# A change to a kernel

A Trainium2 kernel in raw Bass. Each change is traced through the code before it is run; then its result is given, and at the end why.

## The inputs

From the reference program:

~~~python
D_MODEL = 1024
BATCH = 1
SEQ = 512
DEPTH = 1
DEC_BATCH = 8
DEC_SEQ = 8
PAST_LEN = 4096
PAGE_SIZE = 128
CONV_CH = D_MODEL // 2
CONV_WIDTH = 31
N_HEADS = 8
HEAD_DIM = (D_MODEL // 2) // N_HEADS
ATT_W = N_HEADS * HEAD_DIM
N_IDX_HEADS = 8
IDX_DIM = 64
IDX_TOPK_MAX = 256
Q_BLOCK = 128
N_GROUPS = 4
EXPERTS_PER_GROUP = 8
N_EXPERTS = N_GROUPS * EXPERTS_PER_GROUP
TOP_K_IN_GROUP = 2
D_EXPERT = D_MODEL // 4
PLE_DIM = 256
LN_EPS = 1e-5
DEEPNORM_ALPHA = (2.0 * DEPTH) ** 0.25
DEEPNORM_BETA = (8.0 * DEPTH) ** -0.25
IDX_SCALE = (N_IDX_HEADS * IDX_DIM) ** -0.5
IN_SIZES = (CONV_CH, CONV_CH, ATT_W, ATT_W, ATT_W, N_IDX_HEADS * IDX_DIM, IDX_DIM, N_IDX_HEADS, D_MODEL, D_MODEL)
IN_COLS = sum(IN_SIZES)
IN_SPLITS = tuple(int(c) for c in np.cumsum(IN_SIZES)[:-1])
kernel_name = 'hybrid_conv_dsa_hmoe_deepnorm_step'
~~~

The reference program's inputs, by name, type and shape:

~~~text
x_prompt: float32 [1, 512, 1024]
x_sample: float32 [8, 8, 1024]
cache_k: float32 [1, 320, 128, 8, 64]
cache_v: float32 [1, 320, 128, 8, 64]
cache_kidx: float32 [1, 320, 128, 64]
state_conv: float32 [1, 8, 30, 512]
page_table: int32 [8, 32]
p_prompt: float32 [1, 1, 512, 256]
p_sample: float32 [1, 8, 8, 256]
ln0_g: float32 [1024]
ln0_b: float32 [1024]
w_in: float32 [1, 1024, 5192]
b_gate: float32 [1, 2048]
conv_w: float32 [1, 31, 512]
conv_b: float32 [1, 512]
lnc_g: float32 [1, 512]
lnc_b: float32 [1, 512]
w_conv_out: float32 [1, 512, 1024]
w_attn_out: float32 [1, 512, 1024]
w_o: float32 [1, 1024, 1024]
ln1_g: float32 [1, 1024]
ln1_b: float32 [1, 1024]
w_rg: float32 [1, 1024, 4]
b_rg: float32 [1, 4]
w_re: float32 [1, 1024, 32]
b_re: float32 [1, 32]
w_eg: float32 [1, 32, 1024, 256]
w_eu: float32 [1, 32, 1024, 256]
w_ed: float32 [1, 32, 256, 1024]
w_pg: float32 [1, 1024, 1024]
w_pp: float32 [1, 256, 1024]
ln2_g: float32 [1, 1024]
ln2_b: float32 [1, 1024]
~~~

## The kernel

This version passes the check below. Parts that the changes do not touch are left out, as marked.

~~~python
from contextlib import ExitStack
import numpy as np
import concourse.bass as bass
from concourse import mybir
F32 = mybir.dt.float32
I32 = mybir.dt.int32
U32 = mybir.dt.uint32
ALU = mybir.AluOpType
ACT = mybir.ActivationFunctionType
AX = mybir.AxisListType
P = 128
D = 1024
KC = D // P
NP = 512
NB, NQ = 8, 8
NS = NB * NQ
N = NP + NS
HN = N // 2
PT = NP // P
TILES = [(t * P, P) for t in range(PT)] + [(NP, NS)]
NT = len(TILES)
H, HD = 8, 64
CC = H * HD // P
CW = 31
PRE = CW - 1
PAGES, PG, NPOOL = 32, 128, 320
# ... lines 27 to 35 left out
GQ = 4
NGR = NS // GQ
# ... lines 38 to 45 left out
C_A, C_B, C_Q, C_K, C_V, C_QI, C_KI, C_GC, C_GA = 0, 512, 1024, 1536, 2048, 2560, 3072, 3144, 4168
GW = 256
WSLOTS = 3
RING = 4
TR = 4
KXS = 6
KXP = 8
BLK = 32
NSLOT = 6
NVISIT = (2 * N + NE * (BLK - 1)) // BLK
NBLK = -(-NVISIT // 2)
NLIST = 2 * NBLK
# ... lines 58 to 66 left out
def constants():
# ... lines 68 to 91 left out
    at, col, parts = 0, {}, []
    for k, v in c.items():
        col[k] = (at, v.shape[1])
        at += v.shape[1]
        parts.append(v.astype(np.float32))
    return np.ascontiguousarray(np.concatenate(parts, 1)), col
CONST, CCOL = constants()
UNITS = PT * H
# ... lines 100 to 105 stand in the diff
    wide = {"bP": 3.9, "bS": 3.9, "aP": 3.9, "aS": 3.9, "kP": 3.9, "kS": 3.9, "vS": 3.5, "qP": 3.9, "qS": 3.9, "ktok": 1.1, "qtok": 0.7, "v": 3.5, "gcP": 3.9, "gcS": 3.9, "gaP": 3.9, "gaS": 3.9, "cbP": 2.1, "cbS": 2.1, "abP": 3.6, "oT": 0.5, "abS": 1.9, "abT": 0.4,
            "cv": 0.6, "croot": 0.0, "cn": 0.7, "ncS": 0.6, "ncP": 0.6}
    if kind == "pi":
        return 0.13 * (a[0] + 1)
    if kind == "qk":
        return 0.1 + 0.15 * (a[0] // H + 1)
    if kind == "pt":
        return 0.1 + 0.14 * (a[0] // H + 1)
    if kind == "pv":
        return 0.3 + 0.28 * (a[0] // H + 1)
    return wide[kind]
def prompt_jobs():
    jobs = [("ncS",), ("ncP",)] + [("pi", t, h) for t in range(1, PT) for h in range(H)]
    for u in range(0, UNITS + 4, 2):
        jobs += [("qk", u), ("qk", u + 1)] if u < UNITS else []
        jobs += [("pv", u - 4)] if u >= 4 else []
# ... lines 122 to 128 stand in the diff
    jobs += [(kind, g, c) for g in range(4) for c in range(2) for kind in ("gaP", "gaS")]
    return jobs
def sample_jobs():
    def keys(g):
        return [("KQ" if g >= BY_VECTOR else "T", g, j) for j in range(GQ)] if g < NGR else []
    jobs = keys(0)
    for g in range(NGR):
        turned = keys(g + 1)
        jobs += [("QK", g), ("EX", g), ("PT", g)] + turned[:2] + [("PV", g)] + turned[2:] + [("OS", g)]
    return jobs
def columns(kind):
    if kind == "abP":
        return 0, NP
    return (0, HN) if kind[2] == "P" else (HN, HN)
TENSOR = {"T": 1.2, "KQ": 0.0, "QK": 3.2, "EX": 0.0, "PT": 0.8, "PV": 3.1, "OS": 1.0}
SCALAR = {"ncS": 0.7, "ncP": 0.7, "gcP": 0.5, "gcS": 0.5, "gaP": 0.5, "gaS": 0.5, "cv": 0.7, "cn": 4.2, "pv": 0.3, "cbP": 0.5, "cbS": 0.5, "abP": 0.7, "oT": 0.4, "abS": 0.4, "abT": 0.4,
          "T": 1.15, "EX": 1.9, "PT": 0.5, "croot": 1.5}
VECTOR = {"cstat": 1.2, "cnorm": 0.8, "csilu": 0.8, "cbP": 0.45, "cbS": 0.45, "abP": 1.5, "abT": 0.9, "osum": 0.8, "max": 1.1, "sum": 0.2, "om": 0.8, "KQ": 2.3, "weigh": 0.5, "conv": 1.03, "bias": 0.4}
ENDING = [("abP", 0, 0), ("oT",), ("abP", 0, 1), ("abS", 0), ("abP", 1, 0), ("abT", 0), ("abP", 1, 1),
          ("abP", 2, 0), ("abS", 1), ("abP", 2, 1), ("abT", 1), ("abP", 3, 0), ("abP", 3, 1)]
def merged(lead, rng):
    streams = {"sample": sample_jobs(), "prompt": prompt_jobs(), "branch": branch_jobs()}
    jobs, vector_order, ring, slots = [], [], [], []
    pe, act, dve, pool = 0.0, 0.0, 6.0, 0.5
    pe_end, act_end, dve_end, landed = {}, {}, {}, {}
    waiting = [("conv", c, w) for c in range(PCONV, CC) for w in range(CW)]
    def width(job):
        return (job[1] if job[0] in ("pi", "round") else job[1] // H) + 1
    def vector_time(job):
        return {"pi": 0.15 + 0.15 * width(job), "unit": 0.45 + 0.14 * width(job), "round": 0.3 + 0.27 * width(job)}.get(job[0], VECTOR.get(job[0], 0.0))
    def aside():
        nonlocal dve
        vector_order.append(waiting.pop(0))
        dve += vector_time(vector_order[-1])
    def vector(job, ready):
        nonlocal dve
        while waiting and dve + vector_time(waiting[0]) <= ready + 0.4:
            aside()
        dve = max(dve, ready) + vector_time(job)
        vector_order.append(job)
        dve_end[job] = dve
    def settle(last):
        while any(last(job) for job in waiting):
            aside()
    def pending(last):
        return sum(vector_time(j) for j in waiting[:max([n + 1 for n, j in enumerate(waiting) if last(j)], default=0)])
# ... lines 175 to 183 stand in the diff
        if kind not in MICRO and len(ring) >= RING:
            t = max(t, act_end[ring[-RING]])
        if kind in ("T", "KQ"):
            t = max(t, landed[("T",) + a])
        elif kind == "QK":
            keys = dve_end[("KQ", a[0], GQ - 1)] if a[0] >= BY_VECTOR else act_end[("T", a[0], GQ - 1)]
            t = max(t, keys, dve_end.get(("om", a[0] - 1), 0.0))
        elif kind == "PT":
            t = max(t, act_end[("EX", a[0])])
        elif kind == "PV":
            t = max(t, act_end[("PT", a[0])], landed[job])
        elif kind == "OS":
            t = max(t, dve_end[("om", a[0])])
        elif kind == "qk":
            wait = pending(lambda j: j[0] == "bias" and j[1] <= a[0] // H)
            t = max(t, dve + wait - 1.0) if wait else t
        elif kind == "pt":
            t = max(t, dve_end[("weigh", a[0])])
        elif kind == "pv":
            t = max(t, act_end[("pt", a[0] + 1)])
        elif kind == "cv" and a[0] == 0:
            t = max(t, dve + pending(lambda j: j[0] == "conv"))
        elif kind == "cn":
            t = max(t, dve_end[("cnorm", a[0])])
        elif job == ("cbP", 0, 0):
            t = max(t, dve_end[("csilu", NT - 1)])
        elif job == ("gaP", 0, 0):
            t = max(t, pe_end.get(("qk", UNITS - 1), 1e9))
        elif job == ("abP", 0, 0):
            t = max(t, act_end[("pv", UNITS - 2)])
        elif kind == "oT":
            t = max(t, dve_end[("osum", 0)])
        elif kind == "abS":
            t = max(t, act_end[("oT",)])
        elif kind == "abT":
            t = max(t, act_end[("abS", a[0])])
        return t
    def blocked(job):
        if job[0] not in ("pi", "qk", "cbP", "cbS", "abP") or len(slots) < TR:
            return False
        old, following = slots[-TR], slots[1 - TR]
        if job[0] in ("cbP", "cbS", "abP") and following[0] == "qk" and ("weigh", following[1]) not in dve_end:
            return True
        return old[0] == "qk" and ("pt", old[1]) not in pe_end
    def scalar(ready, took):
        nonlocal act
        act = max(act, ready) + took
        return act
    def put(job):
        nonlocal pe
        kind, a = job[0], job[1:]
        jobs.append(job)
        if kind == "KQ":
            vector(job, start(job))
            return
        if kind == "oT":
            vector(("osum", 0), pe_end[("OS", NGR - 1)])
        pe = pe_end[job] = start(job) + (1.6 if kind == "QK" and a[0] >= BY_VECTOR else TENSOR[kind] if kind in TENSOR else cost(job))
        if kind not in MICRO:
            ring.append(job)
        ready = pe
        if kind in ("pi", "qk", "cbP", "cbS", "abP", "abT"):
            if len(slots) >= 4:
                old = slots[-4]
                ready = max(ready, pe_end[("pt", old[1])] if old[0] == "qk" and ("pt", old[1]) in pe_end else dve_end.get(old, 0.0))
            slots.append(job)
        if kind in ("pi", "qk", "pt"):
            act_end[job] = scalar(ready, 0.2 + 0.12 * width(job))
        elif kind == "EX":
            act_end[job] = scalar(dve_end[("max", a[0])], SCALAR[kind])
        elif kind == "croot":
            act_end[job] = scalar(dve_end[("cstat", a[0])], SCALAR[kind])
        elif kind in SCALAR:
            act_end[job] = scalar(ready, SCALAR[kind])
        done = act_end.get(job, pe)
        if kind == "pi":
            vector(job, done)
            if a[1] == H - 1:
                waiting.extend([("round", a[0], r) for r in range(TOPP // 8)] + [("bias", a[0])])
        elif kind == "qk":
            u = a[0]
            settle(lambda j: j[0] == "bias" and j[1] <= u // H)
            vector(("unit", u), done)
            for v in [u - 1] * (u > 0) + [u] * (u == UNITS - 1):
                vector(("weigh", v), scalar(dve_end[("unit", v)], 0.6))
        elif kind in ("cv", "croot", "cn"):
            settle(lambda j: j[0] == "conv")
            vector(({"cv": "cstat", "croot": "cnorm", "cn": "csilu"}[kind], a[0]), done)
        elif kind in ("cbP", "cbS", "abP", "abT"):
            vector(job, done)
        elif kind in ("QK", "PT", "PV"):
            ready = {"QK": pe, "PT": act_end.get(("EX", a[0])), "PV": pe}[kind]
            vector(({"QK": "max", "PT": "sum", "PV": "om"}[kind], a[0]), ready)
        if kind in ("QK", "PV") and a[0] + 1 < NGR:
# ... lines 278 to 280 left out
    while any(streams.values()):
        half = bool(jobs) and jobs[-1][0] == "qk" and jobs[-1][1] % 2 == 0
        if streams["prompt"] and blocked(streams["prompt"][0]):
            turn = streams["prompt"].index(("pt", slots[-TR][1]))
            kept = [job for job in streams["prompt"][:turn] if job[0] == "qk"]
            streams["prompt"][:turn + 1] = [job for job in streams["prompt"][:turn + 1] if job[0] != "qk"] + kept
        free = [k for k in streams if streams[k] and not blocked(streams[k][0])]
        if half and "prompt" in free:
            pick = "prompt"
        else:
            pick = min(free, key=lambda k: start(streams[k][0]) + lead[k] + rng.uniform(0, 1))
        put(streams[pick].pop(0))
    for job in ENDING:
        put(job)
    return dve, jobs, vector_order + waiting
def interleaved():
    best = None
    for seed in range(240):
        rng = np.random.RandomState(seed)
        lead = {k: rng.uniform(-1, 1) for k in ("sample", "prompt", "branch")}
        plan = merged(lead, rng)
        best = plan if best is None or plan[0] < best[0] else best
    return best[1:]
ATTENTION, VJOBS = interleaved()
WO_ORDER = (0, 3, 1, 2)
def schedule():
    jobs = []
    jobs += [("vec",)]
    def turned(i, *pages):
# ... lines 310 to 320 left out
        for kind in "ba":
            for c in range(2):
                jobs += [(kind + "P", g, c), (kind + "S", g, c)]
    for kind in "kq":
        for g in range(2):
            for c in range(2):
                jobs += [(kind + "P", g, c), (kind + "S", g, c)]
    jobs += [("ktok", t) for t in range(NT)] + [("qtok",)]
# ... lines 329 to 335 stand in the diff
    for t in range(NT):
        steps = [("wo", g, t) for g in WO_ORDER] if t < PT else [("woS", i) for i in range(2)]
# ... lines 338 to 347 left out
JOBS = schedule()
RINGED = [j for j in JOBS if j[0] not in MICRO]
NUM = {j: n for n, j in enumerate(RINGED)}
# ... lines 351 to 363 left out
LATE = {j: n for n, j in enumerate(j for j in TJOBS if j[0] in ("wo", "woS", "pg", "pgS", "pp"))}
# ... lines 365 to 369 left out
WGROUPS = ([(C_KI, 72, ("kw", PT), ("kw", PT - 1)), (C_QI, GW, ("qiS", 0), ("qiP", 0, 1)), (C_QI + GW, GW, ("qiT", 0), ("qiP", 1, 1))]
# ... lines 371 to 373 left out
           + [(g * GW, GW, ("cbP", g, 0), ("cbS", g, 1), "w_conv_out") for g in range(4)]
           + [(g * GW, 2 * GW, ("abP", g, 0), ("abP", g + 1, 1), "w_attn_out") for g in (0, 2)]
           + [(g * GW, GW, ("wo", g, 0), ("woS", WO_ORDER.index(g) // 2), "w_o") for g in range(3)]
# ... lines 377 to 382 stand in the diff
for _n, _g in enumerate(WGROUPS):
    _kind = _g[2][0]
    GROUP_OF[{"kw": ("ki",), "qiT": ("qi", 1)}.get(_kind, (_kind.rstrip("PS"),) + _g[2][1:2])] = _n
WKINDS = ("qiP", "kiP", "kw", "bP", "bS", "aP", "aS", "kP", "kS", "qP", "qS", "v", "gcP", "gcS", "gaP", "gaS",
          "cbP", "cbS", "abP", "abS", "wo", "pg", "pp")
def group_of(job):
    kind = job[0]
    if kind in ("kiP", "kw"):
        return GROUP_OF[("ki",)]
    if kind in ("abP", "abS"):
        return GROUP_OF[("ab", job[1] // 2 * 2 if kind == "abP" else 2 * job[1])]
    return GROUP_OF[(kind.rstrip("PS"), job[1])]
CHUNKS = [(0, 80), (80, 160), (160, 224), (224, TOPS)]
# ... lines 396 to 402 stand in the diff
    _due += cost(_j) / _pace
    _take = min(int(_due), PCONV * CW - _n)
    PRODUCTS[_j] = range(_n, _n + _take)
# ... lines 406 to 412 stand in the diff
    before = {n: [] for n in range(len(WGROUPS))}
    place = {j: i for i, j in enumerate(JOBS)}
    n = WSLOTS
# ... lines 416 to 422 stand in the diff
QUERIES_BEFORE = query_loads()
def hold(eng, passed, signal, value):
    eng.wait_ge(signal, value)
    eng.sem_inc(passed, 1)
def program(nc, I, O, S):
    ctx = ExitStack()
    with ctx:
# ... lines 430 to 447 left out
        def sem(name):
            return ctx.enter_context(nc.semaphore(name))
# ... lines 450 to 457 left out
        gate = take(NT, 2)
        ht_at = top[0]
        hT = take(KC, N)
        wring = take(WSLOTS, KC, GW)
# ... lines 462 to 510 left out
        ptm = take(3, P)
# ... lines 512 to 524 left out
        newsel = view(work_at, (NQ, TOPS))
        pbias = [None] + [view(x_at + KC * N + at, (w,)) for at, w in ((0, 2 * P), (2 * P, 3 * P), (5 * P, 4 * P))]
        lst = view(rel_at, (8, TOPS))
# ... lines 528 to 533 stand in the diff
        hot_at = ki_at + 5 * (CLEN + PRE)
        assert hot_at + PAGES * 80 <= q_at
        gaT = view(q_at, (KC, N))
        assert q_at + 2 * CC * N <= q_at + KC * N
        oT = view(q_at + 2 * CC * N + NT * H * HD, (CC, N))
# ... lines 539 to 544 left out
        def region(at, end):
            at = [at]
            def get(*shape):
# ... lines 548 to 562 left out
        def wide_slot(i):
            return wring[:, i].rearrange("p k c -> p (k c)").rearrange("p (k c) -> p k c", k=CC)
# ... lines 565 to 600 left out
        slots = rd(2, NT).bitcast(I32)
# ... lines 602 to 612 left out
        def handed(job, width, rows):
            if job in LATE:
                half = LATE[job] % (2 * TR)
                return tbuf[0:rows, half // 2, half % 2 * GW:half % 2 * GW + width]
            return tbuf[0:rows, TNUM[job] % TR, 0:width]
        PS = [ctx.enter_context(nc.psum_tensor(f"ps{i}", [P, 512], F32)) for i in range(8)]
# ... lines 619 to 629 left out
        w_in_ = [sem(f"w_in{i}") for i in range(WSLOTS)]
        full = sem("full")
# ... lines 632 to 659 left out
        cnorm_ready = sem("cnorm_ready")
        csilu_ready = sem("csilu_ready")
        idx_ready = sem("idx_ready")
        k_in = [sem(f"k_in{j}") for j in range(GQ)]
        v_in = [sem(f"v_in{j}") for j in range(GQ)]
        q_out = sem("q_out")
        qb_in = [sem(f"qb_in{j}") for j in range(GQ)]
        kq_mul = sem("kq_mul")
        kq_done = sem("kq_done")
        ps_clear = sem("ps_clear")
# ... lines 670 to 674 left out
        pv_done = sem("pv_done")
# ... lines 676 to 718 left out
        def _(sp):
# ... lines 720 to 724 left out
            def load_x(i):
                t = LN_ORDER[i]
                at, rows = TILES[t]
                src = I["x_prompt"][at:at + rows, :] if t < PT else I["x_sample"]
# ... lines 729 to 735 stand in the diff
                elif WGROUPS[n][4] == "w_pg":
# ... lines 737 to 744 stand in the diff
            sp.wait_ge(w_in_[WSLOTS - 1], 16)
            load_x(1)
            sp.dma_start(pti, I["pt_rows"]).then_inc(table_in, 16)
            for i, t in enumerate(LN_ORDER):
# ... lines 749 to 754 left out
            def load_queries(k):
                n = BY_VECTOR * GQ + k
                if k == 0:
                    sp.wait_ge(q_out, 16)
                    sp.wait_ge(lg_full, BY_VECTOR)
                if k >= GQ:
                    sp.wait_ge(kq_mul, k - GQ + 1)
                sp.dma_start(qb[:, k % GQ, :], S["q"][n:n + 1, :].to_broadcast([P, H * HD])).then_inc(qb_in[k % GQ], 16)
            for n in range(WSLOTS, len(WGROUPS)):
                for k in QUERIES_BEFORE[n]:
                    load_queries(k)
                if WGROUPS[n][2] == ("wo", 0, 0):
                    sp.wait_ge(full, after("cbS", 3, 1))
                    sp.dma_start(ptok, I["p_prompt"].rearrange("(t p) c -> p t c", p=P)).then_inc(p_in, 16)
                    sp.dma_start(ptoks[0:NS], I["p_sample"]).then_inc(p_in, 16)
                if WGROUPS[n][2] == ("wo", 1, 0):
                    sp.wait_ge(pv_done, NGR)
# ... lines 772 to 776 left out
                if WGROUPS[n][2] == ("pg", 0, 0):
                    sp.wait_ge(taken, TAKEN_AT[("abP", 3, 1)])
# ... lines 779 to 793 left out
                    sp.wait_ge(full, after("woS", 1))
# ... lines 795 to 821 left out
        def _(pl):
            nc.gpsimd.memset(bias, 0.0).then_inc(vpad_ready, 1)
            nc.gpsimd.memset(qz, 0.0).then_inc(qz_clear, 1)
            pl.wait_ge(pages_in, 16)
            src = I["cache_kidx"].rearrange("a (j r) d -> (a j) (r d)", j=KXP)
            for i in range(2):
                for j in range(KXP):
                    m = i * KXP + j
                    if i == 0:
                        nc.gpsimd.tensor_scalar(kxi[:, :, j], pgi, KXP, j, ALU.mult, ALU.add).then_inc(kxi_ready, 1)
                        pl.wait_ge(kxi_ready, j + 1)
                    if m >= KXS:
                        o = m - KXS
                        pl.wait_ge(full, after("kxT", o // KXP, o % KXP, 1))
# ... lines 836 to 838 left out
            pl.wait_ge(full, after("sc", 1, 3, 3))
            nc.gpsimd.memset(gluP[:, :, 0:PRE], 0.0).then_inc(glu_ready, 1)
            pl.wait_ge(glu_ready, 1)
            def gated(c):
                pl.wait_ge(drained, after("aS", c // 2, c % 2))
# ... lines 844 to 847 left out
                pl.wait_ge(glu_ready, 1 + 3 * c + 2)
                nc.gpsimd.tensor_copy(gluS[:, c, :, PRE:], gs[:, c, :].rearrange("p (b q) -> p b q", b=NB)).then_inc(glu_ready, 1)
            def physical_rows(i):
# ... lines 851 to 853 left out
                pl.wait_ge(page_ready, i + 1)
                n = 5 * i
                nc.gpsimd.tensor_tensor(hot, hot, ptf.unsqueeze(2).to_broadcast([P, PAGES, w]), ALU.mult).then_inc(hot_step, 1)
                half = PAGES // 2
                for j in range(4):
                    pl.wait_ge(hot_step, n + 1 + j)
                    nc.gpsimd.tensor_tensor(hot[:, 0:half], hot[:, 0:half], hot[:, half:2 * half], ALU.add).then_inc(hot_step, 1)
                    half //= 2
                pl.wait_ge(hot_step, n + 5)
                nc.gpsimd.tensor_tensor(lst[:, 2, c0:c1], hot[:, 0], hot[:, 1], ALU.add).then_inc(row_ready, 1)
            def conv(c):
                a = acc[:, c % 2]
                for w in range(1, CW):
# ... lines 867 to 871 left out
                    pl.wait_ge(prod_ready, c * CW + w + 1)
                    if w > 1:
                        pl.wait_ge(conv_add, k)
                    if w < CW - 1:
                        nc.gpsimd.tensor_tensor(a[:, 0:CLEN], a[:, 0:CLEN], p[:, 0:CLEN], ALU.add).then_inc(conv_add, 1)
                    else:
                        sample = [v[:, PRE + NP:].rearrange("p (b r) -> p b r", b=NB)[:, :, 0:NQ] for v in (a, p)]
# ... lines 879 to 889 left out
            pl.wait_ge(conv_ready, PCONV)
            pl.wait_ge(conv_add, PCONV * (CW - 1))
            pl.wait_ge(drained, after("offs"))
# ... lines 893 to 899 stand in the diff
            for g in range(NGR):
                if 0 < g <= BY_VECTOR:
                    pl.wait_ge(lg_full, g)
                for j in range(GQ):
# ... lines 904 to 912 stand in the diff
                    pl.wait_ge(y_full, q - NSLOT + 1)
                elif q == 0:
                    pl.wait_ge(first_in, 16)
                pl.indirect_dma_start(eset[q % NSLOT], None, I["w_ex"],
                                      bass.IndirectOffsetOnAxis(ap=widx[:, q:q + 1], axis=0),
                                      bounds_check=NE * P - 1, oob_is_err=False).then_inc(expert_in[q % NSLOT], 16)
            def gather(p):
                if p >= XR:
                    pl.wait_ge(xt_full, p - XR + 1)
# ... lines 922 to 924 left out
            def scatter(q):
                pl.wait_ge(y_act, q + 1)
# ... lines 927 to 929 left out
            pl.wait_ge(wr_in, 48)
            pl.wait_ge(full, after("pT", NT - 1))
            nc.gpsimd.memset(xg[:, 0:XEARLY], 0.0).then_inc(xg_clear, 1)
            pl.wait_ge(xg_clear, 1)
            pl.wait_ge(table_ready, 1)
            for q in range(3):
                load_expert(q)
            pl.wait_ge(glist_ready, 1)
            pl.wait_ge(x1_out, 16 * NT)
            for p in range(XEARLY):
                gather(p)
            pl.wait_ge(full, after("pp", 3, NT - 1))
            for q in range(3, NSLOT - 1):
                load_expert(q)
            pl.wait_ge(taken, TAKEN_AT[("pp", 3, NT - 1)])
            load_expert(NSLOT - 1)
            nc.gpsimd.memset(xg[:, XEARLY:], 0.0).then_inc(xg_clear, 1)
            pl.wait_ge(xg_clear, 2)
# ... lines 948 to 956 left out
        def _(pe):
            def bank(job):
                n = NUM[job]
                if n >= RING:
                    pe.wait_ge(drained, n - RING + 1)
                return PS[n % RING]
# ... lines 963 to 971 stand in the diff
                for k in range(KC):
                    mm = nc.tensor.matmul(out, w[:, k], hT[:, k, a:b], start=(k == 0), stop=(k == KC - 1))
# ... lines 974 to 979 left out
            def paired_rows(out, src, pair):
                for k in range(KC):
                    for half in range(2):
                        mm = nc.tensor.matmul(out[NS * half:NS * half + NS, 0:GW], src[:, k, NP:N], pair[half][:, k],
# ... lines 984 to 990 stand in the diff
                for i in range(2):
                    nb = 4 * i + b
# ... lines 993 to 1006 left out
            def logits(g):
# ... lines 1008 to 1018 left out
                if g >= BY_VECTOR:
# ... lines 1020 to 1023 left out
                    pe.wait_ge(kq_done, (g - BY_VECTOR + 1) * GQ)
# ... lines 1025 to 1030 left out
                pe.wait_ge(k_act, TURN[("T", g, GQ - 1, 1)] + 1)
# ... lines 1032 to 1036 left out
            def turn_weights(g):
# ... lines 1038 to 1040 left out
                for t in range(2):
                    nc.tensor.transpose(PS[4 + m % 2][:, t * P:(t + 1) * P], psm[:, t * P:(t + 1) * P], ident)
                nc.tensor.transpose(PS[4 + m % 2][0:NS, 2 * P:3 * P], psm[:, 2 * P:KEYS], ident).then_inc(k_turned, 1)
            def values(g):
                pe.wait_ge(k_act, TURN[("PT", g, 0)] + 1)
                for t in range(2):
# ... lines 1047 to 1053 stand in the diff
                                          start=False, stop=True)
                mm.then_inc(pv_done, 1)
            def own_rows(g):
                pe.wait_ge(om_ready, g + 1)
                first = NS - GQ - g * GQ
                nc.tensor.matmul(PS[7][0:NS, :], C["qcol"][:, first:first + NS], om,
                                 start=(g == 0), stop=(g == NGR - 1)).then_inc(ot_full, 1)
# ... lines 1061 to 1068 left out
            for job in JOBS:
# ... lines 1070 to 1092 left out
                elif kind == "hT":
# ... lines 1094 to 1097 left out
                    src = ht[0:rows, i, :].rearrange("r (p k) -> r k p", k=KC)
# ... lines 1099 to 1155 left out
                elif kind == "abS":
                    if a[0] == 0:
                        pe.wait_ge(drained, after("oT"))
# ... lines 1159 to 1163 left out
                elif kind == "abT":
                    pe.wait_ge(drained, after("abS", a[0]))
                    for j in range(2):
                        mm = nc.tensor.transpose(ps[:, j * P:(j + 1) * P], brow[:, a[0], j * P:(j + 1) * P], ident)
                elif kind in ("cbP", "cbS", "abP"):
                    src = convo if kind[0] == "c" else oT
                    if job == ("cbP", 0, 0):
                        pe.wait_ge(csilu_ready, NT)
                    if job == ("abP", 0, 0):
                        pe.wait_ge(drained, after("pv", UNITS - 2))
# ... lines 1174 to 1181 left out
                elif kind == "wo":
                    at, rows = TILES[a[1]]
                    pe.wait_ge(taken, TAKEN_AT[("abP", 3, 1)])
# ... lines 1185 to 1196 left out
                elif kind == "pT":
                    rows = TILES[a[0]][1]
                    pe.wait_ge(p_in, 32)
                    src = ptok[:, a[0]] if a[0] < PT else ptoks[0:NS]
# ... lines 1201 to 1221 left out
                elif kind == "x1T":
# ... lines 1223 to 1225 left out
                    src = hres[0:rows, t, :].rearrange("r (p k) -> r k p", k=KC)
# ... lines 1227 to 1230 left out
                elif kind in ("kP", "qP", "bP", "aP"):
                    mm = feature_rows(ps[:, 0:HN], weights(a[1] * P, a[1] * P + P), 0, HN)
                elif kind in ("kS", "qS", "bS", "aS"):
# ... lines 1234 to 1240 stand in the diff
                    for j in range(2):
                        mm = nc.tensor.transpose(ps[:, j * P:(j + 1) * P], qi_rows[:, j * P:(j + 1) * P], ident)
# ... lines 1243 to 1265 left out
                elif kind == "sc":
# ... lines 1267 to 1273 left out
                    for i in range(2):
# ... lines 1275 to 1279 left out
                        mm.then_inc(full, 1)
# ... lines 1281 to 1318 left out
                mm.then_inc(full, 1)
# ... lines 1320 to 1350 left out
            pe.wait_ge(drained, len(RINGED))
# ... lines 1352 to 1386 left out
        def _(act):
# ... lines 1388 to 1390 left out
            def root(n, rows):
                act.wait_ge(var_ready, n + 1)
                nc.scalar.activation(mv[0:rows, 3:4], mv[0:rows, 2:3], ACT.Sqrt).then_inc(root_ready, 1)
            def hand_over(job, width, rows=P, func=cp, scale=1.0):
                i = TNUM[job] - (2 * TR if job in LATE else TR)
                if i >= 0:
                    old = TJOBS[i]
                    if old[0] == "qk":
                        act.wait_ge(full, after("pt", old[1]))
# ... lines 1400 to 1424 left out
            def keys_act(g, j):
# ... lines 1426 to 1429 left out
                for t in range(2):
                    m = TURN[("T", g, j, t)]
                    act.wait_ge(k_turned, m + 1)
                    nc.scalar.activation(kts[:, j, :, t * P:(t + 1) * P], PS[4 + m % 2].rearrange("p (c k) -> p c k", c=CC), cp).then_inc(k_act, 1)
# ... lines 1434 to 1439 left out
            def weights_act(g):
                m = TURN[("PT", g, 0)]
                act.wait_ge(k_turned, m + 1)
                if g:
                    act.wait_ge(pv_done, g)
                nc.scalar.activation(ptm.rearrange("p t r -> p (t r)"), PS[4 + m % 2][:, 0:3 * P], cp).then_inc(k_act, 1)
            roots = NT
            for job in JOBS:
# ... lines 1448 to 1465 left out
                act.wait_ge(full, n + 1)
# ... lines 1467 to 1478 left out
                elif kind == "qiT":
                    for half in range(2):
                        for d in range(2):
                            for e in range(2):
                                src = ps[64 * e:64 * e + 64, 0:2 * P].rearrange("p (j h b q) -> p h b j q", j=2, h=2, b=NB)
# ... lines 1484 to 1571 left out
                elif kind == "cv":
                    rows = TILES[a[0]][1]
                    if a[0] >= 2:
                        act.wait_ge(full, after("cn", a[0] - 2))
# ... lines 1576 to 1661 left out
            def sigmoid_act(q):
# ... lines 1663 to 1665 left out
                nc.scalar.activation(sig, PS[2 + q % 2][:, 0:F // 4], ACT.Sigmoid).then_inc(s_done, 1)
            def rows_act(q):
# ... lines 1668 to 1670 left out
                nc.scalar.activation(ys[q % YR], PS[5 + q % 2][:, 0:D // 4], cp).then_inc(y_act, 1)
# ... lines 1672 to 1682 left out
        def _(dve):
# ... lines 1684 to 1722 left out
            L = [lst[:, i, :] for i in range(8)]
            V = nc.vector
            page, key, row = L[0], L[1], L[2]
# ... lines 1726 to 1773 left out
            def slot(job, width, rows=P):
                dve.wait_ge(drained, NUM[job] + 1)
                return handed(job, width, rows)
            dve.wait_ge(drained, after("offs"))
            V.tensor_copy(qs, qT[:, :, NP:N]).then_inc(qs_ready, 1)
            V.memset(PS[6][:, :], 0.0).then_inc(ps_clear, 1)
            def spread_queries(g):
                for e in range(2):
                    o = 64 * e
                    V.tensor_copy(qz[o:o + 64, g % 2].rearrange("p n c h -> p n (c h)")[:, :, e::10],
                                  qs[o:o + 64, :, g * GQ:(g + 1) * GQ].rearrange("p c n -> p n c")).then_inc(qz_ready, 1)
# ... lines 1785 to 1788 left out
            V.tensor_copy(kts[:, :, :, TOPS:], kT[:, :, NP:N].unsqueeze(1).to_broadcast([P, GQ, CC, NS])).then_inc(ps_clear, 1)
            V.tensor_copy(knew, kT[:, :, NP:N]).then_inc(ps_clear, 1)
            def key_products(g, j):
                k = (g - BY_VECTOR) * GQ + j
                if k == 0:
                    dve.wait_ge(lg_full, BY_VECTOR)
# ... lines 1795 to 1797 left out
                dve.wait_ge(qb_in[j], 16 * (g - BY_VECTOR + 1))
# ... lines 1799 to 1805 left out
            def conv_tap(c, w):
# ... lines 1807 to 1809 left out
                src = (gluP[:, c, w:w + NP], gluS[:, c, :, w:w + NQ])
# ... lines 1811 to 1839 left out
            def unit(u):
# ... lines 1841 to 1845 left out
            def weigh(u):
# ... lines 1847 to 1870 left out
            for job in VJOBS:
# ... lines 1872 to 1885 left out
                elif kind == "cstat":
                    rows = TILES[a[0]][1]
                    dve.wait_ge(drained, after("cv", a[0]))
# ... lines 1889 to 1896 left out
                elif kind == "csilu":
                    at, rows = TILES[a[0]]
                    dve.wait_ge(drained, after("cn", a[0]))
                    V.tensor_tensor(convo[:, :, at:at + rows], convo[:, :, at:at + rows], csig[:, a[0] % 2, :, 0:rows],
                                    ALU.mult).then_inc(csilu_ready, 1)
                elif kind in ("cbP", "cbS"):
                    at, n = columns(kind)
                    m = mixT[:, 2 * a[0] + a[1], at:at + n]
                    V.tensor_tensor(m, m, slot(job, n), ALU.mult).then_inc(taken, 1)
                elif kind in ("abP", "abT"):
                    if job == ("abP", 0, 0):
                        dve.wait_ge(taken, TAKEN_AT[("cbS", 3, 1)])
                    gated_add(job)
                elif kind == "osum":
                    dve.wait_ge(ot_full, NGR)
                    V.tensor_copy(osum[0:NS], PS[7][0:NS, :]).then_inc(os_ready, 1)
# ... lines 1913 to 1924 left out
                elif kind == "om":
                    g = a[0]
                    dve.wait_ge(pv_done, g + 1)
                    if g:
                        dve.wait_ge(ot_full, g)
                    V.scalar_tensor_tensor(om.rearrange("p (h d) -> p h d", h=H), PS[6].rearrange("p (h d) -> p h d", h=H),
                                           sm[:, 11:12], C["own"].unsqueeze(2).to_broadcast([P, H, HD]), ALU.mult, ALU.mult).then_inc(om_ready, 1)
# ... lines 1932 to 1943 left out
                        V.scalar_tensor_tensor(r, r, ALPHA, slot(("wo", g, t), GW, rows), ALU.mult, ALU.add).then_inc(taken, 1)
# ... lines 1945 to 2027 left out
            def blocks_and_slots():
# ... lines 2029 to 2041 left out
                now, last = turns[:, NSLOT:], turns[:, 0:NLIST]
# ... lines 2043 to 2132 left out
def kernel(**inputs):
# ... lines 2134 to 2138 left out
    arrays = {
# ... lines 2140 to 2143 left out
        "pt_rows": np.tile(np.repeat(pt, NQ, 0), (2, 1)), "pt_cols": pt.reshape(2, P).T,
# ... lines 2145 to 2160 left out
    I = {k: nc.dram_tensor("in_" + k, v.shape, mybir.dt.from_np(v.dtype), kind="ExternalInput").ap() for k, v in arrays.items()}
# ... lines 2162 to 2177 left out
~~~

## The check

Each version is built for the chip and then run in the instruction-level simulator with its race detector on. The run must end, and the outputs must be finite and agree with the reference within bounds. A version can fail by a data race, a semaphore race, a deadlock, NaN or inf, wrong values, a read of memory that it has not written, or a refusal by the build. The simulator fills memory that was never written with NaN and refuses most reads of bytes that still belong to an earlier tile.

## Change 1, to the kernel above

~~~diff
--- before.py
+++ after.py
@@ -100,6 +100,7 @@
 PCONV = 2
 GATES = [[("gcP", g, c), ("gcS", g, c)] for g in range(4) for c in range(2)]
 BY_VECTOR = 8
+VPAIR = 2
 MICRO = ("T", "KQ", "QK", "EX", "PT", "PV", "OS", "croot", "lroot")
 def cost(job):
     kind, a = job[0], job[1:]
@@ -122,7 +123,7 @@
         jobs += [("pt", u - 2), ("pt", u - 1)] if 2 <= u < UNITS + 2 else []
     return jobs
 def branch_jobs():
-    jobs = [job for gate in GATES[3:] for job in gate] + [("cv", 0), ("croot", 0)]
+    jobs = [job for gate in GATES[5:] for job in gate] + [("cv", 0), ("croot", 0)]
     for t in range(NT):
         jobs += ([("cv", t + 1)] if t + 1 < NT else []) + [("cn", t)] + ([("croot", t + 1)] if t + 1 < NT else [])
     jobs += [(kind, g, c) for g in range(4) for c in range(2) for kind in ("cbP", "cbS")]
@@ -175,9 +176,14 @@
     def gather(g, keys, free):
         nonlocal pool
         pool = max(pool, free + 0.3)
-        for j in range(GQ):
+        if keys:
+            for j in range(GQ):
+                pool += 2.5
+                landed[("T", g, j)] = pool + 2.3
+        for j in range(VPAIR):
             pool += 2.5
-            landed[("T", g, j) if keys else ("PV", g)] = pool + (2.3 if keys else 2.8)
+        if not keys:
+            landed[("PV", g)] = pool + 2.8
     def start(job):
         kind, a = job[0], job[1:]
         t = pe
@@ -329,7 +335,7 @@
     for g in range(2):
         jobs += [("v", g, t) for t in range(PT)]
     jobs += [("vS", 0)]
-    jobs += [job for gate in GATES[:3] for job in gate]
+    jobs += [job for gate in GATES[:5] for job in gate]
     jobs += [("offs",)]
     jobs += ATTENTION
     jobs += [("pT", t) for t in range(NT)]
@@ -377,6 +383,20 @@
            + [(g * GW, GW, ("pg", g, 0), ("pgS", g // 2), "w_pg") for g in range(4)]
            + [(g * GW, GW, ("pp", g, 0), ("pp", g, NT - 1), "w_pp") for g in range(4)])
 WGROUPS.sort(key=lambda group: NUM[group[2]])
+GROUP_AT = {g[2]: n for n, g in enumerate(WGROUPS)}
+LENT_FROM, LENT_TO = GROUP_AT[("gcP", 0, 0)], GROUP_AT[("wo", 0, 0)]
+def ring_slots():
+    slots = []
+    for n in range(len(WGROUPS)):
+        last = {s: max([m for m in range(n) if slots[m] == s], default=s - WSLOTS) for s in range(WSLOTS)}
+        if LENT_FROM < n < LENT_TO:
+            del last[slots[LENT_FROM]]
+        slots.append(min(last, key=last.get))
+    return slots
+SLOT = ring_slots()
+LENT = SLOT[LENT_FROM]
+BEFORE = [max([m for m in range(n) if SLOT[m] == SLOT[n]], default=None) for n in range(len(WGROUPS))]
+USE = [SLOT[:n + 1].count(SLOT[n]) for n in range(len(WGROUPS))]
 LAST_USE = [NUM[group[3]] for group in WGROUPS]
 assert LAST_USE == sorted(LAST_USE)
 GROUP_OF = {}
@@ -396,7 +416,7 @@
 MAP_AT = {1: 21, 2: 46}
 CLEN = PRE + NP + NB * (PRE + NQ) - PRE
 PRODUCTS = {}
-_beside = RINGED[NUM[("bP", 1, 0)]:NUM[("offs",)]]
+_beside = RINGED[NUM[("bP", 1, 0)]:NUM[GATES[3][0]]]
 _pace = sum(cost(_j) for _j in _beside) / (PCONV * CW + 0.5)
 _n, _due = 0, 0.0
 for _j in _beside:
@@ -406,7 +426,6 @@
     _n += _take
     _due -= _take
 assert _n == PCONV * CW
-GROUP_AT = {g[2]: n for n, g in enumerate(WGROUPS)}
 PG0 = GROUP_AT[("pg", 0, 0)]
 ROOT_BEFORE = {("kxT", 0, 0, 0): 0, ("sc", 0, 0, 0): 1, ("sc", 0, 0, 2): 2, ("sc", 0, 1, 0): 3, ("sc", 0, 1, 2): 4}
 def query_loads():
@@ -416,7 +435,7 @@
     for k in range((NGR - BY_VECTOR) * GQ):
         g, j = divmod(k, GQ)
         at = place[("KQ", BY_VECTOR + g - 1, j)] if g else place[("QK", BY_VECTOR - 1)]
-        while place[RINGED[LAST_USE[n - WSLOTS]]] < at:
+        while place[("PV", NGR - 1) if n == LENT_TO else RINGED[LAST_USE[BEFORE[n]]]] < at:
             n += 1
         before[n].append(k)
     return before
@@ -528,6 +547,11 @@
         ptile = view(kt_at, (2, PT, P))
         vec_rows = ktok
         unit_rows = view(ki_at, (2 * GQ, 2 * H * HD))
+        lent_rows = wring[:, LENT].rearrange("p k c -> p (k c)").rearrange("p (r d) -> p r d", d=H * HD)
+        def value_rows(g, j, t):
+            if g % 2 and j < VPAIR:
+                return lent_rows[:, 2 * j + t, :]
+            return unit_rows[:, 2 * j + t, H * HD:]
         hres = view(ki_at, (NT, D))
         acc = view(ki_at, (2, CLEN + PRE))
         prod = view(ki_at + 2 * (CLEN + PRE), (3, CLEN + PRE))
@@ -729,7 +753,9 @@
                 sp.dma_start(xt[0:rows, i % 2, :], src).then_inc(x_in[i % 2], 16)
             def load_w(n):
                 if n >= WSLOTS:
-                    sp.wait_ge(full, LAST_USE[n - WSLOTS] + 1)
+                    sp.wait_ge(full, LAST_USE[BEFORE[n]] + 1)
+                if n == LENT_TO:
+                    sp.wait_ge(pv_done, NGR)
                 at, cols = WGROUPS[n][:2]
                 if len(WGROUPS[n]) == 4:
                     src = I["w_in"].rearrange("(p k) c -> p k c", k=KC)
@@ -737,8 +763,8 @@
                     src = I["w_pg"].rearrange("(p k) c -> p k c", k=KC)
                 else:
                     src = I[WGROUPS[n][4]].rearrange("(k p) c -> p k c", p=P)
-                slot = wide_slot(n % WSLOTS) if cols > GW else wring[:, n % WSLOTS, 0:src.shape[1], 0:cols]
-                sp.dma_start(slot, src[:, :, at:at + cols]).then_inc(w_in_[n % WSLOTS], 16)
+                slot = wide_slot(SLOT[n]) if cols > GW else wring[:, SLOT[n], 0:src.shape[1], 0:cols]
+                sp.dma_start(slot, src[:, :, at:at + cols]).then_inc(w_in_[SLOT[n]], 16)
             for n in range(WSLOTS):
                 load_w(n)
             sp.dma_start(cst[:, P:], I["const"][:, P:]).then_inc(const_in, 16)
@@ -893,7 +919,7 @@
             def gather_half(g, j, half, landed):
                 n = g * GQ + j
                 for t in range(2):
-                    pl.indirect_dma_start(unit_rows[:, 2 * j + t, half * H * HD:(half + 1) * H * HD], None,
+                    pl.indirect_dma_start(value_rows(g, j, t) if half else unit_rows[:, 2 * j + t, 0:H * HD], None,
                                           I["cache_kv"].rearrange("n (h d) -> (n h) d", h=2),
                                           bass.IndirectOffsetOnAxis(ap=half_offs[:, half, t, n:n + 1], axis=0)
                                           ).then_inc(landed[j], 16)
@@ -904,9 +930,13 @@
                     if g > BY_VECTOR:
                         pl.wait_ge(kq_mul, (g - 1 - BY_VECTOR) * GQ + j + 1)
                     gather_half(g, j, 0, k_in)
+                if g > 1:
+                    pl.wait_ge(pv_done, g - 1)
+                for j in range(VPAIR):
+                    gather_half(g, j, 1, v_in)
                 if g:
                     pl.wait_ge(pv_done, g)
-                for j in range(GQ):
+                for j in range(VPAIR, GQ):
                     gather_half(g, j, 1, v_in)
             def load_expert(q):
                 if q >= NSLOT:
@@ -963,9 +993,9 @@
             def group(job):
                 if job in GROUP_AT:
                     n = GROUP_AT[job]
-                    pe.wait_ge(w_in_[n % WSLOTS], 16 * (n // WSLOTS + 1))
+                    pe.wait_ge(w_in_[SLOT[n]], 16 * USE[n])
                 if job[0] in WKINDS and job[:2] != ("wo", 3):
-                    group.slot = group_of(job) % WSLOTS
+                    group.slot = SLOT[group_of(job)]
             def weights(c0, c1):
                 return wring[:, group.slot, :, c0:c1]
             def feature_rows(out, w, a, b):
@@ -984,7 +1014,7 @@
                                               start=(k == 0), stop=(k == KC - 1))
                 return mm
             def slot_of(kind, g):
-                return wring[:, GROUP_OF[(kind, g)] % WSLOTS, :, 0:GW]
+                return wring[:, SLOT[GROUP_OF[(kind, g)]], :, 0:GW]
             pairs = []
             def head_sums(c, b):
                 pe.wait_ge(drained, after("sc", 1, c, b))
@@ -1047,7 +1077,7 @@
                     for j in range(GQ):
                         if t == 0:
                             pe.wait_ge(v_in[j], 32 * (g + 1))
-                        nc.tensor.matmul(PS[6][32 * j:32 * j + H, :], ptm[:, t, 32 * j:32 * j + H], unit_rows[:, 2 * j + t, H * HD:],
+                        nc.tensor.matmul(PS[6][32 * j:32 * j + H, :], ptm[:, t, 32 * j:32 * j + H], value_rows(g, j, t),
                                          start=(t == 0), stop=False)
                 for j in range(GQ):
                     mm = nc.tensor.matmul(PS[6][32 * j:32 * j + H, :], ptm[0:NS, 2, 32 * j:32 * j + H], vtok[0:NS, PT, :],
@@ -1234,7 +1264,7 @@
                     mm = feature_rows(ps[:, 0:HN], weights(a[1] * P, a[1] * P + P), HN, N)
                 elif kind == "qiS":
                     pe.wait_ge(drained, after("hT", PT, 1))
-                    pe.wait_ge(w_in_[GROUP_OF[("qi", 1)] % WSLOTS], 16)
+                    pe.wait_ge(w_in_[SLOT[GROUP_OF[("qi", 1)]]], 16 * USE[GROUP_OF[("qi", 1)]])
                     mm = paired_rows(ps, hT, [slot_of("qi", i) for i in range(2)])
                 elif kind == "qiT":
                     pe.wait_ge(drained, after("qiS", 0))
~~~

### Trace

1. Hunks in order.
- `VPAIR = 2` is added.
- `branch_jobs` starts at `GATES[5:]`, and `schedule` puts `GATES[:5]` before `offs`.
- The planner's `gather` models two value gathers early and lets the rest follow.
- `ring_slots` replaces `n % WSLOTS` by `SLOT`, with `LENT`, `BEFORE` and `USE`.
- `_beside` ends at `GATES[3][0]`; `GROUP_AT` moves up.
- `query_loads` uses `BEFORE` and treats `LENT_TO` specially.
- `lent_rows` and `value_rows` place the value rows of odd g, j < 2, in weight slot `LENT`.
- `load_w` uses `BEFORE`, `SLOT`, and waits `pv_done >= NGR` at `LENT_TO`.
- Pool: `gather_half` writes `value_rows`. Values j = 0, 1 wait for `pv_done >= g - 1`, and values j = 2, 3 for `pv_done >= g`. All increment `v_in[j]`.
- PE: `group`, `slot_of` and `qiS` use `SLOT` and `USE`; `values` reads `value_rows`.

2. Gates. Each gate is one (g, c), so `GATES[:5]` is g0 c0, g0 c1, g1 c0, g1 c1, g2 c0. The remaining `GATES[5:]` holds g2 c1, g3 c0, g3 c1. No gate is lost or doubled. `_beside` used to run up to `offs`, which stood directly after `GATES[2]`; now it stops at `GATES[3][0]`, the same set. The assertion on `_n` therefore sees the same numbers. The gates' output region `mixT` is placed in lines left out, so its earlier tenants cannot be checked here.

3. Does `ring_slots` begin as before? With n = 0, `last` is {0: -3, 1: -2, 2: -1}, so slot 0; n = 1 gives slot 1; n = 2 slot 2; n = 3 sees {0: 0, 1: 1, 2: 2} and takes slot 0. Up to `LENT_FROM` it equals n % 3. Every n >= 3 has a `BEFORE` that is not None. `USE[n]` counts the loads into the slot, n included, so `16 * USE[n]` matches the increments on `w_in_[SLOT[n]]`. At `LENT_TO`, the slot with the oldest group is `LENT`, so `BEFORE[LENT_TO] = LENT_FROM`. This holds.

4. Can two slots for the groups in between deadlock PE against SP? Group n now waits for the last use of a group two earlier. The branch stream (gc, then cb, then ga) opens one group at a time. When group n opens, at most one other is open. `assert LAST_USE == sorted(LAST_USE)` makes that one n - 1, so n - 2 is finished. The ab groups follow in `ENDING`, one after the other. Whether the new random plan satisfies that assertion cannot be computed by hand; with sequential groups in each stream it plausibly does.

5. Is the query loading still free of a cycle? A query whose `at` is the place of a KQ job is issued before the first group whose awaited place is not below `at`. For `LENT_TO` that place is `("PV", NGR - 1)`, later than every KQ. So the eight-group query series is issued before SP sits on `pv_done >= 16`. PE reaches PV 15 without the wo weights, since wo follows `ATTENTION`. No cycle appears.

6. Lent slot bounds and ownership. `wring[:, LENT]` is 8 * 256 = 2048 elements, and `lent_rows` is 4 rows of 512. The index 2 * j + t reaches 3 for j = 1, t = 1. The weights of gc group 0 are last read by `("gcS", 0, 1)`, before `offs` on PE; Pool passes `pl.wait_ge(drained, after("offs"))` first. The next weight load into it waits `pv_done >= NGR`. Entry and exit are both ordered. The operand is an SBUF row of the same shape as the one it replaces.

7. Are the value buffers free when rewritten? For j < 2, trip g reuses the buffer of trip g - 2. `pl.wait_ge(pv_done, g - 1)` means `values(0)` to `values(g - 2)` have finished. The increment sits on the last matmul of `values`, and the Trainium skill's TensorE page states that matmuls start and complete in program order, so the earlier reads are covered. g = 2 waits for 1, g = 9 for 8, g = 15 for 14. For j = 2, 3 the one buffer is guarded by `pv_done >= g`, as before. The write-after-read side closes.

8. The other direction: does `pe.wait_ge(v_in[j], 32 * (g + 1))` still prove that trip g's rows have landed? The wait was sound when trip g + 1's gather could start only after `values(g)`, that is, after PE had already passed the wait. Now run Pool for j = 0:
- g = 0: neither `pv_done` wait applies. Two indirect DMAs go to `unit_rows`, each adding 16 to `v_in[0]` (total 32). Then j = 2, 3.
- g = 1: the key gathers wait `lg_full >= 1`. `if g > 1` is false, so two DMAs into `lent_rows` start at once, adding another 32 to `v_in[0]`.
- PE in `values(0)` waits `v_in[0] >= 32`.

Does `lg_full >= 1` imply that value gather 0 landed? `lg_full` counts logits, from QK 0, which depends on keys (`k_in`) and not on `v_in`. QK 0 stands before PV 0 in `sample_jobs`. No printed Pool line waits on `v_in`.

9. Middle trip, g = 6, then 7. Trip 6 issues its j = 0 DMAs after `pv_done >= 5`, then waits `pv_done >= 6` for j = 2, 3. Trip 7 waits `lg_full >= 7`, gathers keys, then `pv_done >= 6`, already true. Its j = 0 DMAs start while `values(6)` may not have passed its wait for `v_in[0] >= 224`. Four DMAs on `v_in[0]`, two for trip 6 and two for trip 7, can be outstanding together. Last trip, 14 then 15: trip 15 needs `pv_done >= 14`, and `values(14)` waits for 480, while trip 15's increments lead to 512. On Pool's side the pattern is the same throughout.

10. Could the one Pool queue order them? The skill's DMA page states that the semaphore is raised by each of up to 16 engines independently, that nothing orders DMAs across those engines, and that two DMAs in flight on one semaphore can let a wait pass before the earlier one has landed. It asks for one semaphore per in-flight slot. So, as far as `v_in[0]` alone shows, the value 32 in `values(0)` can be composed of, say, 28 increments from trip 0 and 4 from trip 1. Issue order on the queue alone does not order them. `v_in` still has one entry per j, while the buffers for j = 0 and 1 became two. The lines that create semaphores and the passing uses (`expert_in[q % NSLOT]`, `w_in_` per slot, `x_in[i % 2]`) keep one semaphore per buffer; here that rule is broken.

11. Remaining place: the same wait covers the read of `unit_rows` by the `values` matmul, so a data race on those bytes follows from the same fault. For j = 2, 3 the next gather follows `pv_done >= g`, so `v_in[2]` and `v_in[3]` stay sound. `w_in_[LENT]` gets no gather increments.

12. Weighing. The ring, lent slot, query loads and buffer reuse close on printed lines. What stays open is `v_in[0]` and `v_in[1]`, where, as far as those semaphores alone show, the wait of `values(g)` can be met by increments of gather g + 1; nothing orders those increments with the wait. The likely report is a semaphore race, ahead of the data race that derives from it. A failing assertion on `LAST_USE` is a smaller possibility. A pass would need the detector to count same-queue gathers as ordered, which the Trainium skill does not support.

Verdict before the run: it fails with a semaphore race (chance of passing: 12 in 100).

### Result

The version failed with a semaphore race.

~~~text
SemaphoreRace: PE (I-4294) waits for semaphore $158 v_in0 >= 256, which can be met by Pool (I-990) (incremented it to 240), Pool (I-993) (incremented it to 256) and also by Pool (I-1041) (incremented it to 272), Pool (I-1044) (incremented it to 288): on hardware the wait may pass after either.
~~~

## Trying a fix

Step 10 found this fault. In the message, PE's wait for `v_in0 >= 256` belongs to `values(7)`; Pool's 240 and 256 are trip 7, and 272 and 288 are trip 8. Each of the two alternating buffers of j = 0, 1 needs its own semaphore.

~~~diff
--- before.py
+++ after.py
@@ -687,4 +687,5 @@
         k_in = [sem(f"k_in{j}") for j in range(GQ)]
         v_in = [sem(f"v_in{j}") for j in range(GQ)]
+        v_odd = [sem(f"v_odd{j}") for j in range(VPAIR)]
         q_out = sem("q_out")
         qb_in = [sem(f"qb_in{j}") for j in range(GQ)]
@@ -934,5 +935,5 @@
                     pl.wait_ge(pv_done, g - 1)
                 for j in range(VPAIR):
-                    gather_half(g, j, 1, v_in)
+                    gather_half(g, j, 1, v_odd if g % 2 else v_in)
                 if g:
                     pl.wait_ge(pv_done, g)
@@ -1077,5 +1078,6 @@
                     for j in range(GQ):
                         if t == 0:
-                            pe.wait_ge(v_in[j], 32 * (g + 1))
+                            pair = j < VPAIR
+                            pe.wait_ge(v_odd[j] if pair and g % 2 else v_in[j], 32 * ((g // 2 if pair else g) + 1))
                         nc.tensor.matmul(PS[6][32 * j:32 * j + H, :], ptm[:, t, 32 * j:32 * j + H], value_rows(g, j, t),
                                          start=(t == 0), stop=False)
~~~

Trip g + 2 is now the next to raise the semaphore of trip g, after `pv_done >= g + 1`, hence after the wait in `values(g)`. Per parity the count is `32 * (g // 2 + 1)`, reaching 256 at trips 14 and 15. The two extra semaphores should fit, though the total is not printed. The larger risk is a hidden fault, such as the earlier tenants of `mixT` under the two gates moved forward. Chance of passing: 84 in 100.

The patched version passed the check.

The run confirms that the patch cures the fault, on the simulator only, since the patched version was not run on a chip. Neither feared risk showed: the build took the two extra semaphores, and the two gates moved forward raised no report. The patch adds no wait and gives up no overlap that the change set out to gain, only two semaphores. `v_in[2]` and `v_in[3]` keep one buffer each and need no mending.

## Why change 1 failed

The rule that decides the case is on the Trainium skill's DMA page: when two DMAs in flight share one semaphore, a wait for the first one's count can pass before the first has fully landed, so the page advises one semaphore per in-flight slot. Before the change, all value gathers of trip g + 1 needed `pv_done >= g + 1`, hence came after PE's waits of trip g. After it, the gathers of j = 0, 1 in trip g + 1 are ordered neither after those waits nor after the increments that they count.

Results on a chip can be wrong too: that page reports stale data measured on trn2 when two in-flight DMAs share a semaphore.

The trace in hindsight. The forecast was right. Steps 8 to 10 decided it, and their 32, 224, 480 and 512 recount correctly. Why the message names the pair of trips that it does, and not the first pair, it does not show.

Step 4 is false in "Group n now waits for the last use of a group two earlier": the first two groups after `LENT_FROM` still wait for one three earlier; the later ones before `LENT_TO` wait for n - 2. This alters nothing in the verdict.

Step 4's `LAST_USE` assertion was left as plausible; the build reached the simulator, so it held. Step 2 left `mixT` to lines not printed; the patched version passed with the gates moved. The data race that step 11 derives was not reported in the patched version either, whose two buffers have separate semaphores.

To carry over. When a buffer is doubled so that a DMA may start one trip earlier, check that each copy has its own completion semaphore, or that the next DMA on a shared one is ordered after the consumer's wait or after the increments which that wait counts.
